# A change to a kernel

A Trainium2 kernel in Tile. Each change is traced through the code before it is run; then its result is given, and at the end why.

## The inputs

From the reference program:

~~~python
D_MODEL = 1024
BATCH = 1
SEQ = 1024
DEPTH = 1
FOX_HEADS = 8
FOX_HEAD_DIM = 128
FOX_WIDTH = FOX_HEADS * FOX_HEAD_DIM
FOX_BLOCK = 128
GDN_HEADS = 8
GDN_HEAD_K = 128
GDN_HEAD_V = 128
GDN_K_WIDTH = GDN_HEADS * GDN_HEAD_K
GDN_V_WIDTH = GDN_HEADS * GDN_HEAD_V
GDN_CONV = 4
GDN_CONV_CH = 2 * GDN_K_WIDTH + GDN_V_WIDTH
GDN_CHUNK = 64
D_FF = 2816
FFN_CONV = 3
EPS = 1e-6
IN_SIZES = (FOX_WIDTH, FOX_WIDTH, FOX_WIDTH, FOX_HEADS,
            GDN_K_WIDTH, GDN_K_WIDTH, GDN_V_WIDTH, GDN_HEADS, GDN_HEADS, GDN_V_WIDTH,
            D_MODEL, D_MODEL)
D_IN = sum(IN_SIZES)
kernel_name = "fox_gdn_parallel_hybrid_convffn"
_drawn_inputs = setup_inputs
def setup_inputs(seed: int = 0) -> dict:
    key = jax.random.key(seed)
    ks = jax.random.split(key, 20)
    L, D = DEPTH, D_MODEL
    nrm = jax.random.normal
    x = nrm(ks[0], (BATCH, SEQ, D), jnp.float32)
    norm_mix = 1.0 + 0.05 * nrm(ks[1], (L, D), jnp.float32)
    w_in = nrm(ks[2], (L, D, D_IN), jnp.float32) * D ** -0.5
    fox_f_bias = 3.0 + 0.5 * nrm(ks[3], (L, FOX_HEADS), jnp.float32)
    gdn_conv_w = nrm(ks[4], (L, GDN_CONV, GDN_CONV_CH), jnp.float32) * GDN_CONV ** -0.5
    gdn_a_log = jnp.log(jax.random.uniform(ks[5], (L, GDN_HEADS), jnp.float32, 1.0, 16.0))
    dt = jnp.exp(jax.random.uniform(ks[6], (L, GDN_HEADS), jnp.float32, math.log(1e-3), math.log(1e-1)))
    gdn_dt_bias = dt + jnp.log(-jnp.expm1(-dt))
    gdn_norm = 1.0 + 0.05 * nrm(ks[7], (L, GDN_HEAD_V), jnp.float32)
    w_branch_fox = nrm(ks[8], (L, FOX_WIDTH, D), jnp.float32) * FOX_WIDTH ** -0.5
    w_branch_gdn = nrm(ks[9], (L, GDN_V_WIDTH, D), jnp.float32) * GDN_V_WIDTH ** -0.5
    w_out = nrm(ks[10], (L, D, D), jnp.float32) * D ** -0.5
    norm_ffn = 1.0 + 0.05 * nrm(ks[11], (L, D), jnp.float32)
    w_up = nrm(ks[12], (L, D, 2 * D_FF), jnp.float32) * D ** -0.5
    ffn_conv_w = nrm(ks[13], (L, FFN_CONV, 2 * D_FF), jnp.float32) * FFN_CONV ** -0.5
    w_down = nrm(ks[14], (L, D_FF, D), jnp.float32) * D_FF ** -0.5
    norm_final = 1.0 + 0.05 * nrm(ks[15], (D,), jnp.float32)
    return {"x": x, "norm_mix": norm_mix, "w_in": w_in, "fox_f_bias": fox_f_bias,
            "gdn_conv_w": gdn_conv_w, "gdn_a_log": gdn_a_log, "gdn_dt_bias": gdn_dt_bias,
            "gdn_norm": gdn_norm, "w_branch_fox": w_branch_fox, "w_branch_gdn": w_branch_gdn,
            "w_out": w_out, "norm_ffn": norm_ffn, "w_up": w_up, "ffn_conv_w": ffn_conv_w,
            "w_down": w_down, "norm_final": norm_final}
def setup_inputs(seed=0):
    import zlib
    import numpy as np
    out = dict(_drawn_inputs(seed))
    spreads = {}
    factors = {'gdn_norm': 3.276}
    for name, (base, spread) in spreads.items():
        noise = np.random.default_rng([zlib.crc32(name.encode()), seed]).standard_normal(out[name].shape)
        drawn = base * np.exp(spread * noise) if base else spread * noise
        out[name] = __import__('jax').numpy.asarray(drawn.astype(out[name].dtype))
    for name, factor in factors.items():
        out[name] = (out[name] * factor).astype(out[name].dtype)
    return out
~~~

## The kernel

This version passes the check below. Parts that the changes do not touch are left out, as marked.

~~~python
from contextlib import ExitStack
import numpy as np
import concourse.bass as bass
import concourse.tile as tile
from concourse import mybir
from concourse.masks import make_identity
F32 = mybir.dt.float32
F32R = mybir.dt.float32r
AF = mybir.ActivationFunctionType
ALU = mybir.AluOpType
AX = mybir.AxisListType
PSUM = bass.MemoryType.PSUM
DRAM = bass.MemoryType.DRAM
P = 128
S = 1024
D = 1024
KD = D // P
NT = S // P
H = 8
NB = S // P
FF = 2816
KF = FF // P
EPS = 1e-6
# ... lines 24 to 30 stand in the diff
    def dump(self, name, ap):
        if name in self.dbg:
            self.nc.sync.dma_start(self.dbg[name], ap)
    def split(self, hi, lo, src, lo_eng=None):
        nc = self.nc
        nc.scalar.copy(hi, src)
        (lo_eng or nc.vector).tensor_tensor(lo, src, hi.bitcast(F32), ALU.subtract)
    def wsplit(self, src):
        nc = self.nc
        wr = self.st.tile([P, 1024], F32, tag="wr", bufs=3, name="wr")
        nc.sync.dma_start(wr, src)
        wh = self.st.tile([P, 1024], F32R, tag="wh", bufs=2, name="wh")
# ... lines 43 to 59 stand in the diff
        nc.gpsimd.tensor_scalar(out, x, float(mul), float(add), op0=ALU.mult, op1=ALU.add)
        n = out.shape[-1]
# ... lines 62 to 67 left out
    def run(self):
        tc = self.tc
        with ExitStack() as ctx:
            self.cp = ctx.enter_context(tc.tile_pool(name="const", bufs=1))
# ... lines 72 to 91 stand in the diff
            with tc.tile_pool(name="yout", bufs=1, reuse_waits="tile") as zp:
                self.z = [zp.tile([P, S], F32, name=f"z{e}") for e in range(KD)]
                self.merge()
                right.close()
                psum.close()
# ... lines 97 to 108 stand in the diff
                self.ffn_down()
                psum.close()
    def constants(self):
# ... lines 112 to 122 left out
        def load(name, shape, src):
            t = cp.tile(shape, F32, name=name)
            nc.scalar.dma_start(t, src)
            return t
        self.nm = load("nm", [P, KD], a["norm_mix"])
        self.nf = load("nf", [P, KD], a["norm_ffn"])
        self.cw = load("cw", [P, 24, 4], a["gdn_conv_w"])
        self.fw = load("fw", [P, 2 * KF, 3], a["ffn_conv_w"])
        self.fb = load("fb", [P, H], a["fox_f_bias"].partition_broadcast(P))
# ... lines 132 to 138 stand in the diff
        nc.scalar.activation(sq, xt, AF.Square, accum_out=ss)
        rs = pool.tile([P, 1], F32, tag=tag + "r", bufs=2, name="nrs")
# ... lines 141 to 171 stand in the diff
                o = ps[:, 0:VGW]
# ... lines 173 to 200 stand in the diff
        tc, nc = self.tc, self.nc
        cp = self.cp
        def tl(name, h=H):
            return cp.tile([P, h, NT], F32, name=name)
# ... lines 205 to 207 left out
        def bc(x, h=H):
            return x.unsqueeze(2).to_broadcast([P, h, NT])
        v = nc.vector
        self.gc, self.egc, self.ngc = tl("gc"), tl("egc"), tl("ngc")
        self.dkl, self.egl, self.beta = tl("dkl"), tl("egl"), tl("beta")
        self.rows_d = self.dr.tile([2 * H * NT, P], F32, name="rows")
        with tc.tile_pool(name="scal", bufs=1) as pool:
# ... lines 215 to 236 left out
            ps = self.ms.tile([P, 512], F32, tag="ms", name="ms")
            nc.tensor.matmul(ps[:, 0:P], self.tri, gf, start=True, stop=True)
            ps2 = self.ms.tile([P, 512], F32, tag="ms", name="ms")
# ... lines 240 to 259 left out
            ps3 = self.ms.tile([P, 512], F32, tag="ms", name="ms")
# ... lines 261 to 271 left out
    def gdn_inputs(self):
        tc, nc, a = self.tc, self.nc, self.a
        dr, cp = self.dr, self.cp
        self.kt_d = [dr.tile([P, S], F32, name=f"ktd{h}") for h in range(H)]
        self.kT_d = [dr.tile([P, S], F32, name=f"kTd{h}") for h in range(H)]
        self.vt_d = [dr.tile([P, S], F32, name=f"vtd{h}") for h in range(H)]
        self.qd_d = [dr.tile([P, S], F32, name=f"qdd{h}") for h in range(H)]
        self.at_d = [dr.tile([P, S], F32, name=f"atd{h}") for h in range(H)]
        self.aq_d = [dr.tile([P, S], F32, name=f"aqd{h}") for h in range(H)]
        sumk = cp.tile([P, H, NB], F32, name="sumk")
# ... lines 282 to 288 stand in the diff
                for s in (1, 2, 3):
                    nc.vector.scalar_tensor_tensor(acc[:, s:], ps[:, :S - s], cw[:, c, 3 - s:4 - s], acc[:, s:],
                                                   op0=ALU.mult, op1=ALU.add)
                th = pool.tile([P, S], F32, tag="th", bufs=2, name="th")
                nc.scalar.activation(th, acc, AF.Tanh, scale=0.5)
                r = pool.tile([P, S], F32, tag=tag, bufs=2, name=tag)
                nc.vector.scalar_tensor_tensor(r, th, 1.0, acc, op0=ALU.add, op1=ALU.mult)
                return r
            def tok(src, dst, ssum):
                for g in range(2):
                    ps = self.ms.tile([P, 512], F32, tag="ms", name="ms")
                    for j in range(4):
                        n = 4 * g + j
                        nc.tensor.transpose(ps[:, j * P:(j + 1) * P], src[:, n * P:(n + 1) * P], self.ident)
                    if dst is not None:
                        nc.vector.tensor_copy(dst[:, g * 512:(g + 1) * 512], ps)
                    if ssum is not None:
                        sq = pool.tile([P, 512], F32, tag="sq", bufs=2, name="sq")
# ... lines 307 to 314 stand in the diff
                dt = pool.tile([P, S], F32, tag="dt", bufs=1, name="dt")
                nc.gpsimd.affine_select(out=gr.rearrange("p (n c) -> p n c", n=NB),
                                        in_=gr.rearrange("p (n c) -> p n c", n=NB),
                                        compare_op=ALU.is_ge, fill=NEG, base=0, pattern=[[0, NB], [1, P]],
                                        channel_multiplier=-1)
# ... lines 320 to 334 stand in the diff
                for src, dst in ((kT, at), (qT, aq)):
                    for g in range(2):
                        ps = self.ms.tile([P, 512], F32, tag="ms", name="ms")
                        for j in range(4):
                            sl = slice((4 * g + j) * P, (4 * g + j + 1) * P)
# ... lines 340 to 350 stand in the diff
        self.rsqrt(rk, sumk, 1.0, 4 * EPS)
        self.rsqrt(self.rq, sumq, 1.0, 4 * EPS)
        nc.vector.tensor_scalar(self.rq, self.rq, QSCALE, None, op0=ALU.mult)
        self.brk, self.brk2, self.kbn = tl("brk"), tl("brk2"), tl("kbn")
        nc.vector.tensor_tensor(self.brk, self.beta, rk, ALU.mult)
        nc.vector.tensor_tensor(self.brk2, self.brk, rk, ALU.mult)
        nc.vector.scalar_tensor_tensor(self.kbn, self.brk2, -1.0, self.egc, op0=ALU.mult, op1=ALU.mult)
        nc.vector.tensor_scalar(self.brk, self.brk, 0.5, None, op0=ALU.mult)
        self.dump("at0", self.at_d[0])
        self.dump("aq0", self.aq_d[0])
        self.dump("kt0", self.kt_d[0])
        self.dump("vt0", self.vt_d[0])
# ... lines 363 to 368 stand in the diff
        nt = ip.tile([P, Q, Q], F32, name="invn")
        y = ip.tile([P, Q, Q], F32, name="invy")
        br = ip.tile([P, Q], F32, name="invb")
        brt = ip.tile([Q, P], F32, name="invbt")
        self.br_d = dr.tile([Q, P], F32, name="brd")
# ... lines 374 to 376 left out
        ps = self.ms.tile([P, 512], F32, tag="ms", name="ms")
# ... lines 378 to 381 left out
        ps2 = self.ms.tile([P, 512], F32, tag="ms", name="ms")
        nc.tensor.matmul(ps2[0:Q, 0:Q], self.ident[:, Q:P], b2, start=True, stop=True)
        nc.vector.tensor_copy(self.brh.rearrange("p h n -> p (h n)"), ps2[0:Q, 0:Q])
        for s in range(2):
            nc.sync.dma_start(br[s * Q:(s + 1) * Q, :], self.br_d[:, s * Q:(s + 1) * Q])
            for h in range(H):
                src = self.at_d[h].rearrange("m (n c) -> n m c", n=NB)
# ... lines 389 to 393 left out
        for r in range(4):
            sl = slice(16 * r, 16 * r + 16)
            nc.vector.tensor_tensor(nt[:, sl], nt[:, sl], br.unsqueeze(1).to_broadcast([P, 16, Q]), ALU.mult)
        yield
        for m in range(Q - 1):
            n, w = m + 1, Q - 1 - m
            tmp = ip.tile([P, 32 * 32], F32, tag="invt", bufs=1, name="invt")
# ... lines 401 to 404 left out
            yield
        nc.sync.dma_start(self.y_d, y)
        for r in range(4):
            sl = slice(16 * r, 16 * r + 16)
            nc.vector.tensor_copy(nt[0:Q, sl, :], y[0:Q, :, sl].rearrange("p i c -> p c i"))
# ... lines 410 to 436 stand in the diff
                nc.gpsimd.affine_select(out=cd.rearrange("p (n c) -> p n c", n=NT),
# ... lines 438 to 450 stand in the diff
                p = pool.tile([P, n], F32, tag=f"p{t}", name=f"p{t}")
                mx = pool.tile([P, 4], F32, tag="mx", bufs=4, name="mx")
                top = NEG
                for lo in range(0, n, w):
                    sp = self.ms.tile([P, 512], F32, tag="ms", name="ms")
                    sl = slice(lo, lo + max(w, 2 * P))
                    o = sp[:, 0:sl.stop - lo]
                    nc.tensor.matmul(o, qh[:, tsl], kh[:, sl], start=True, stop=False)
                    nc.tensor.matmul(o, qh[:, tsl], kl[:, sl], start=False, stop=False)
                    nc.tensor.matmul(o, ql[:, tsl], kh[:, sl], start=False, stop=True)
                    for c0, c1, src in ((lo, min(lo + w, t * P), cr), (max(lo, t * P), lo + w, cd)):
                        if c0 >= c1:
                            continue
                        i = (c0 > lo) + 2 * (lo > 0)
# ... lines 465 to 477 stand in the diff
                    t0 = max(j, 4 * half)
                    off = (t0 - 4 * half) * P
                    tp = self.ms.tile([P, 512], F32, tag="ms", name="ms")
                    for t in range(t0, last + 1):
                        o = (t - 4 * half) * P
                        nc.tensor.transpose(tp[:, o:o + P], pts[t][:, j * P:(j + 1) * P], self.ident)
# ... lines 484 to 528 stand in the diff
                def ld(tag, src, bufs=2):
                    t = pool.tile([P, NB, P], F32, tag=tag, bufs=bufs, name=tag)
                    nc.sync.dma_start(t, view(src))
# ... lines 532 to 539 left out
                xt = pool.tile([P, NB, P], F32, tag="sxt", bufs=2, name="sxt")
# ... lines 541 to 543 left out
                kt = ld("skt", self.kt_d[h])
                kT = ld("skT", self.kT_d[h])
                vb = ld("svt", self.vt_d[h])
                aq = ld("saq", self.aq_d[h])
                qd = ld("sqd", self.qd_d[h])
                gz = pool.tile([P, NB, P], F32, tag="sgz", bufs=1, name="sgz")
# ... lines 550 to 568 stand in the diff
                nc.gpsimd.tensor_tensor(gz, gz, self.gn.unsqueeze(1).to_broadcast([P, NB, P]), ALU.mult)
                yield
                o = pool.tile([P, NB, P], F32, tag="so", bufs=2, name="so")
                sumo = pool.tile([P, NB], F32, tag="sumo", bufs=2, name="sumo")
                st = None
                for n in range(NB):
                    us = self.ms.tile([P, 512], F32, tag="ms", name="ms")
                    r = vb[:, n, :]
                    if n:
                        nc.tensor.matmul(us[:, 0:P], kT[:, n, :], st, start=True, stop=True)
# ... lines 579 to 588 stand in the diff
                        if n:
                            nc.vector.scalar_tensor_tensor(s2, st, self.egl[:, h, n:n + 1], us[:, 2 * P:3 * P],
# ... lines 591 to 601 stand in the diff
                    yield
# ... lines 603 to 607 left out
                nc.vector.scalar_tensor_tensor(rs, rs, 0.5, f, op0=ALU.mult, op1=ALU.mult)
# ... lines 609 to 637 stand in the diff
                    if br == 0:
# ... lines 639 to 642 left out
                    th = pool.tile([P, S], F32R, tag="bh", bufs=KD + 1, name="bh")
                    tl = pool.tile([P, S], F32R, tag="bl", bufs=KD + 1, name="bl")
                    self.split(th, tl, r)
                    bh.append(th)
                    bl.append(tl)
# ... lines 648 to 654 stand in the diff
                        nc.vector.scalar_tensor_tensor(g, g, 1.0, ps, op0=ALU.add, op1=ALU.mult)
                        nc.gpsimd.tensor_tensor(self.z[e], self.z[e], g, ALU.add)
        self.dump("y0", self.z[0])
    def rows_product(self, ps, k, nk, wh, wl, yh, yl):
        nc = self.nc
        for i, o in enumerate(ps):
            tsl = slice(i * P, (i + 1) * P)
            for lhs, w, first, last in ((yh, wh, True, False), (yh, wl, False, False), (yl, wh, False, True)):
                for j in range(2):
# ... lines 664 to 695 stand in the diff
                for s in (1, 2):
                    nc.vector.scalar_tensor_tensor(acc[:, s:], ps[:, :S - s], fw[:, c, 2 - s:3 - s], acc[:, s:],
# ... lines 698 to 706 stand in the diff
        tc, nc, a = self.tc, self.nc, self.a
        with tc.tile_pool(name="down", bufs=1, reuse_waits="tile") as pool:
            nfin = pool.tile([P, D], F32, name="nfin")
            nc.scalar.dma_start(nfin, a["norm_final"].partition_broadcast(P))
            for t0 in (0, 4):
                ps = [self.mm.tile([P, D], F32, tag="mm", name="mm") for _ in range(4)]
                for k in range(KF):
                    wh, wl = self.wsplit(a["w_down"][k])
# ... lines 715 to 721 stand in the diff
                    nc.sync.dma_start(ht, self.h_d[t])
                    nc.vector.tensor_tensor(ht, ps[i], ht, ALU.add)
                    sq = pool.tile([P, D], F32, tag="osq", bufs=1, name="osq")
                    ss = pool.tile([P, 1], F32, tag="oss", bufs=2, name="oss")
                    nc.scalar.activation(sq, ht, AF.Square, accum_out=ss)
# ... lines 727 to 731 left out
def layout(inputs):
# ... lines 733 to 739 left out
    tok = np.concatenate([ff, ga, gb, fv, gz], axis=1)
# ... lines 741 to 777 left out
~~~

## The check

Each version is built for the chip and then run in the instruction-level simulator with its race detector on. The run must end, and the outputs must be finite and agree with the reference within bounds. A version can fail by a data race, a semaphore race, a deadlock, NaN or inf, wrong values, a read of memory that it has not written, or a refusal by the build. The simulator fills memory that was never written with NaN and refuses most reads of bytes that still belong to an earlier tile. Tile gives a tile its slot at its first write; tiles of one tag take their slots in the order in which the code first writes them, while other ready work may be reordered; a deadlock over slots is found when the kernel is built.

## Change 1, to the kernel above

~~~diff
--- before.py
+++ after.py
@@ -24,7 +24,22 @@
 NEG = -1e30
 NVG = 7
 VGW = 296
+FOX_DENSE = [3] * 11 + [11] + [5, 5, 5, 5, 5, 5, 5, 5, 5, 5, 2, 0]
 QSCALE = 128.0 ** -0.5
+def take(gen, n):
+    for _ in range(n):
+        if next(gen, DONE) is DONE:
+            return
+def run(gen):
+    while True:
+        try:
+            next(gen)
+        except StopIteration as e:
+            return e.value
+def finish(gen):
+    for _ in gen:
+        pass
+DONE = object()
 class Block:
     def __init__(self, tc, a, out, dbg=None):
         self.tc, self.nc, self.a, self.out, self.dbg = tc, tc.nc, a, out, dbg or {}
@@ -43,17 +58,19 @@
         wl = self.st.tile([P, 1024], F32R, tag="wl", bufs=2, name="wl")
         self.split(wh, wl, wr, nc.gpsimd)
         return wh, wl
-    def dense(self, src, ah, al, pool):
+    def dense(self, src, ah, al, by_half=False):
         nc = self.nc
         wh, wl = self.wsplit(src)
-        ps = pool.tile([P, 1024], F32, tag="mm", name="mm")
-        for k in range(KD):
-            w_h, w_l = wh[:, k * P:(k + 1) * P], wl[:, k * P:(k + 1) * P]
-            for w, act, first, last in ((w_h, ah, True, False), (w_h, al, False, False), (w_l, ah, False, True)):
-                for j in range(2):
-                    sl = slice(j * 512, (j + 1) * 512)
-                    nc.tensor.matmul(ps[:, sl], w, act[k][:, sl],
-                                     start=(first and k == 0), stop=(last and k == KD - 1))
+        ps = self.mm.tile([P, 1024], F32, tag="mm", name="mm")
+        for halves in (((0,), (1,)) if by_half else ((0, 1),)):
+            for k in range(KD):
+                w_h, w_l = wh[:, k * P:(k + 1) * P], wl[:, k * P:(k + 1) * P]
+                for w, act, first, last in ((w_h, ah, True, False), (w_h, al, False, False), (w_l, ah, False, True)):
+                    for j in halves:
+                        sl = slice(j * 512, (j + 1) * 512)
+                        nc.tensor.matmul(ps[:, sl], w, act[:, k, sl],
+                                         start=(first and k == 0), stop=(last and k == KD - 1))
+                        yield
         return ps
     def rsqrt(self, out, x, mul, add):
         nc = self.nc
@@ -72,20 +89,23 @@
             self.st = ctx.enter_context(tc.tile_pool(name="stream", bufs=2))
             self.dr = ctx.enter_context(tc.tile_pool(name="scratch", bufs=1, space=DRAM))
             self.constants()
+            ctx.enter_context(tc.manual_schedule(engines={mybir.EngineType.PE}))
             psum, right = ExitStack(), ExitStack()
             self.mm = psum.enter_context(tc.tile_pool(name="ps_mm", bufs=2, space=PSUM))
             self.ms = psum.enter_context(tc.tile_pool(name="ps_ms", bufs=4, space=PSUM))
             with tc.tile_pool(name="hn", bufs=1) as hp:
-                self.hnh = [hp.tile([P, S], F32R, name=f"hnh{k}") for k in range(KD)]
-                self.hnl = [hp.tile([P, S], F32R, name=f"hnl{k}") for k in range(KD)]
+                self.hnh = hp.tile([P, KD, S], F32R, name="hnh")
+                self.hnl = hp.tile([P, KD, S], F32R, name="hnl")
                 self.head_in()
                 self.scalars()
-                self.gdn_inputs()
+                self.qk = right.enter_context(tc.tile_pool(name="qk", bufs=1, side="right", reuse_waits="tile"))
+                q, k = self.gdn_inputs()
+                self.gen_gates = self.gates()
                 with tc.tile_pool(name="inv", bufs=1, reuse_waits="tile") as ip:
                     inv = self.inverse(ip)
-                    self.fox(inv)
-                    for _ in inv:
-                        pass
+                    self.fox(inv, q, k)
+                    finish(inv)
+                right.close()
                 yp = right.enter_context(tc.tile_pool(name="ygdn", bufs=1, side="right", reuse_waits="tile"))
                 self.yg = [yp.tile([P, S], F32, name=f"yg{h}") for h in range(H)]
                 self.gdn_scan()
@@ -97,12 +117,12 @@
                 self.mm = psum.enter_context(tc.tile_pool(name="ps_mm2", bufs=3, space=PSUM, reuse_waits="tile"))
                 self.ms = psum.enter_context(tc.tile_pool(name="ps_ms2", bufs=2, space=PSUM, reuse_waits="tile"))
                 hp2 = right.enter_context(tc.tile_pool(name="hn2", bufs=1, side="right", reuse_waits="tile"))
-                self.h2h = [hp2.tile([P, S], F32R, name=f"h2h{k}") for k in range(KD)]
-                self.h2l = [hp2.tile([P, S], F32R, name=f"h2l{k}") for k in range(KD)]
-                self.mix_out()
+                self.h2h = hp2.tile([P, KD, S], F32R, name="h2h")
+                self.h2l = hp2.tile([P, KD, S], F32R, name="h2l")
+                first = self.mix_out()
             with tc.tile_pool(name="hid", bufs=1, reuse_waits="tile") as hp:
                 self.hid = [hp.tile([P, S], F32, name=f"hid{k}") for k in range(KF)]
-                self.ffn_up()
+                self.ffn_up(first)
                 right.close()
                 psum.close()
                 self.mm = psum.enter_context(tc.tile_pool(name="ps_mm3", bufs=4, space=PSUM, reuse_waits="tile"))
@@ -132,7 +152,7 @@
         self.al = load("al", [P, H], a["gdn_a_log"].partition_broadcast(P))
         self.db = load("db", [P, H], a["gdn_dt_bias"].partition_broadcast(P))
         self.gn = load("gn", [P, P], a["gdn_norm"].partition_broadcast(P))
-    def norm_transpose(self, xt, rs_tile, nw, hi, lo, t, pool, ms, tag):
+    def norm_rows(self, xt, pool, tag):
         nc = self.nc
         sq = pool.tile([P, D], F32, tag=tag + "q", bufs=1, name="nsq")
         ss = pool.tile([P, 1], F32, tag=tag + "s", bufs=2, name="nss")
@@ -141,31 +161,35 @@
         self.rsqrt(rs, ss, 1.0 / D, EPS)
         xn = pool.tile([P, D], F32, tag=tag + "n", bufs=2, name="nxn")
         nc.vector.tensor_scalar(xn, xt, rs, None, op0=ALU.mult)
+        return xn
+    def norm_columns(self, xn, nw, hi, lo, t, pool, tag):
+        nc = self.nc
+        tsl = slice(t * P, (t + 1) * P)
         for g in range(2):
-            ps = ms.tile([P, 512], F32, tag="ms", name="ms")
+            ps = self.ms.tile([P, 512], F32, tag="ms", name="ms")
             for j in range(4):
                 k = 4 * g + j
                 nc.tensor.transpose(ps[:, j * P:(j + 1) * P], xn[:, k * P:(k + 1) * P], self.ident)
-            tmp = pool.tile([P, 512], F32, tag=tag + "t", bufs=2, name="ntmp")
-            nc.vector.tensor_tensor(tmp.rearrange("p (k t) -> p k t", k=4), ps.rearrange("p (k t) -> p k t", k=4),
+            tmp = pool.tile([P, 4, P], F32, tag=tag + "t", bufs=2, name="ntmp")
+            nc.vector.tensor_tensor(tmp, ps.rearrange("p (k t) -> p k t", k=4),
                                     nw[:, 4 * g:4 * g + 4].unsqueeze(2).to_broadcast([P, 4, P]), ALU.mult)
-            for j in range(4):
-                k = 4 * g + j
-                sl = slice(t * P, (t + 1) * P)
-                self.split(hi[k][:, sl], lo[k][:, sl], tmp[:, j * P:(j + 1) * P])
+            self.split(hi[:, 4 * g:4 * g + 4, tsl], lo[:, 4 * g:4 * g + 4, tsl], tmp)
+            yield
     def head_in(self):
         tc, nc, a = self.tc, self.nc, self.a
         self.vd = self.dr.tile([S, 2 * D], F32, name="vd")
         self.sm = self.cp.tile([P, NT, 24], F32, name="sm")
         with tc.tile_pool(name="hin", bufs=2) as pool:
-            def wgroup(g):
+            def wload(g):
                 wr = pool.tile([P, KD * VGW], F32, tag="vwr", bufs=2, name="vwr")
                 nc.sync.dma_start(wr, a["w_tok"][g])
+                return wr
+            def wgroup(wr, eng):
                 wh = pool.tile([P, KD * VGW], F32R, tag="vwh", bufs=2, name="vwh")
                 wl = pool.tile([P, KD * VGW], F32R, tag="vwl", bufs=2, name="vwl")
                 for q in range(4):
                     sl = slice(q * 2 * VGW, (q + 1) * 2 * VGW)
-                    self.split(wh[:, sl], wl[:, sl], wr[:, sl], nc.gpsimd)
+                    self.split(wh[:, sl], wl[:, sl], wr[:, sl], eng)
                 return wh, wl
             def rows(g, t, wh, wl):
                 ps = self.ms.tile([P, 512], F32, tag="ms", name="ms")
@@ -173,28 +197,31 @@
                 ts_ = slice(t * P, (t + 1) * P)
                 for k in range(KD):
                     w_h, w_l = wh[:, k * VGW:(k + 1) * VGW], wl[:, k * VGW:(k + 1) * VGW]
-                    nc.tensor.matmul(o, self.hnh[k][:, ts_], w_h, start=(k == 0), stop=False)
-                    nc.tensor.matmul(o, self.hnh[k][:, ts_], w_l, start=False, stop=False)
-                    nc.tensor.matmul(o, self.hnl[k][:, ts_], w_h, start=False, stop=(k == KD - 1))
+                    nc.tensor.matmul(o, self.hnh[:, k, ts_], w_h, start=(k == 0), stop=False)
+                    nc.tensor.matmul(o, self.hnh[:, k, ts_], w_l, start=False, stop=False)
+                    nc.tensor.matmul(o, self.hnl[:, k, ts_], w_h, start=False, stop=(k == KD - 1))
                 ev = pool.tile([P, VGW], F32, tag="vev", bufs=3, name="vev")
-                nc.vector.tensor_copy(ev, o)
+                nc.scalar.copy(ev, o)
                 lo = 0
                 if g == 0:
                     nc.vector.tensor_copy(self.sm[:, t, :], ev[:, 0:24])
                     lo = 24
                 c0 = g * VGW + lo - 24
                 nc.sync.dma_start(self.vd[ts_, c0:c0 + VGW - lo], ev[:, lo:VGW])
-            xts = []
+            xn = []
             for t in range(NT):
                 xt = pool.tile([P, D], F32, tag="x", bufs=3, name="xt")
                 nc.sync.dma_start(xt, a["x"][t * P:(t + 1) * P, :])
-                xts.append(xt)
                 if t == 0:
-                    w0 = wgroup(0)
-                self.norm_transpose(xt, None, self.nm, self.hnh, self.hnl, t, pool, self.ms, "x")
-                rows(0, t, *w0)
+                    wr = wload(0)
+                    w0 = wgroup(wr, nc.vector)
+                xn.append(self.norm_rows(xt, pool, "x"))
+                finish(self.norm_columns(xn[t], self.nm, self.hnh, self.hnl, t, pool, "x"))
+                if t:
+                    rows(0, t - 1, *w0)
+            rows(0, NT - 1, *w0)
             for g in range(1, NVG):
-                w = wgroup(g)
+                w = wgroup(wload(g), nc.gpsimd)
                 for t in range(NT):
                     rows(g, t, *w)
     def scalars(self):
@@ -282,7 +309,7 @@
         sumq = cp.tile([P, H, NB], F32, name="sumq")
         with tc.tile_pool(name="gin", bufs=2, reuse_waits="tile") as pool:
             def conv_silu(c, tag):
-                ps = self.dense(a["w_gdn"][c], self.hnh, self.hnl, self.mm)
+                ps = yield from self.dense(a["w_gdn"][c], self.hnh, self.hnl)
                 acc = pool.tile([P, S], F32, tag="acc", bufs=2, name="acc")
                 cw = self.cw
                 nc.scalar.activation(acc, ps, AF.Copy, scale=cw[:, c, 3:4])
@@ -307,8 +334,14 @@
                         nc.scalar.activation(sq, ps, AF.Square)
                         nc.vector.tensor_reduce(ssum[:, 4 * g:4 * g + 4], sq.rearrange("p (n d) -> p n d", n=4),
                                                 axis=AX.X, op=ALU.add)
-            for h in range(H):
-                qT = conv_silu(h, "qT")
+                    yield
+            def head(h):
+                qT = yield from conv_silu(h, "qT")
+                kT = yield from conv_silu(H + h, "kT")
+                vT = yield from conv_silu(2 * H + h, "vT")
+                return products(h, qT, kT, vT)
+            def products(h, qT, kT, vT):
+                nc.sync.dma_start(self.kT_d[h], kT)
                 gr = self.row(pool, h, "gr", 1)
                 eg = pool.tile([P, S], F32, tag="eg", bufs=1, name="eg")
                 nc.scalar.activation(eg, gr, AF.Exp)
@@ -320,15 +353,12 @@
                 for n in range(NB):
                     sl = slice(n * P, (n + 1) * P)
                     nc.scalar.activation(dt[:, sl], gr[:, sl], AF.Exp, bias=self.ngc[:, h, n:n + 1])
-                kT = conv_silu(H + h, "kT")
-                nc.sync.dma_start(self.kT_d[h], kT)
-                tok(qT, None, sumq[:, h])
                 qd = pool.tile([P, S], F32, tag="qd", bufs=1, name="qd")
                 nc.gpsimd.tensor_tensor(qd, qT, eg, ALU.mult)
                 nc.sync.dma_start(self.qd_d[h], qd)
-                vT = conv_silu(2 * H + h, "vT")
+                yield from tok(qT, None, sumq[:, h])
                 kt = pool.tile([P, S], F32, tag="kt", bufs=1, name="kt")
-                tok(kT, kt, sumk[:, h])
+                yield from tok(kT, kt, sumk[:, h])
                 nc.sync.dma_start(self.kt_d[h], kt)
                 at = pool.tile([P, S], F32, tag="at", bufs=1, name="at")
                 aq = pool.tile([P, S], F32, tag="aq", bufs=1, name="aq")
@@ -340,11 +370,28 @@
                             nc.tensor.matmul(ps[:, j * P:(j + 1) * P], kT[:, sl], src[:, sl], start=True, stop=True)
                         sl = slice(g * 512, (g + 1) * 512)
                         nc.vector.tensor_tensor(dst[:, sl], ps, dt[:, sl], ALU.mult)
+                        yield
                 nc.sync.dma_start(self.at_d[h], at)
                 nc.sync.dma_start(self.aq_d[h], aq)
                 vt = pool.tile([P, S], F32, tag="vt", bufs=1, name="vt")
-                tok(vT, vt, None)
+                yield from tok(vT, vt, None)
                 nc.sync.dma_start(self.vt_d[h], vt)
+            def capture(gen, box):
+                box.append((yield from gen))
+            rest = iter(())
+            for h in range(H):
+                box = []
+                for i, _ in enumerate(capture(head(h), box)):
+                    if i % 13 == 12:
+                        take(rest, 1)
+                finish(rest)
+                rest = box[0]
+            box = []
+            for load in (self.query, self.keys):
+                for i, _ in enumerate(capture(load(0), box)):
+                    if i % 9 == 8:
+                        take(rest, 1)
+            finish(rest)
         def tl(name):
             return cp.tile([P, H, NB], F32, name=name)
         rk, self.rq = tl("rk"), tl("rq")
@@ -363,6 +410,7 @@
         self.dump("qd0", self.qd_d[0])
         self.dump("rk", rk)
         self.dump("rq", self.rq)
+        return box
     def inverse(self, ip):
         tc, nc, dr = self.tc, self.nc, self.dr
         Q = 64
@@ -410,27 +458,34 @@
         nc.sync.dma_start(self.x_d, nt[0:Q])
         yield
         self.dump("yd", self.y_d)
-    def fox(self, inv):
+    def query(self, h):
+        nc, pool = self.nc, self.qk
+        ps = yield from self.dense(self.a["w_fox"][h], self.hnh, self.hnl)
+        qh = pool.tile([P, S], F32R, tag="qh", name="qh")
+        ql = pool.tile([P, S], F32R, tag="ql", name="ql")
+        nc.scalar.activation(qh, ps, AF.Copy, scale=QSCALE)
+        nc.vector.scalar_tensor_tensor(ql, ps, QSCALE, qh.bitcast(F32), op0=ALU.mult, op1=ALU.subtract)
+        return qh, ql
+    def keys(self, h):
+        pool = self.qk
+        ps = yield from self.dense(self.a["w_fox"][H + h], self.hnh, self.hnl)
+        kh = pool.tile([P, S], F32R, tag="kh", name="kh")
+        kl = pool.tile([P, S], F32R, tag="kl", name="kl")
+        self.split(kh, kl, ps)
+        return kh, kl
+    def gates(self):
+        nc = self.nc
+        self.gt_d = [self.dr.tile([P, S], F32, name=f"gtd{e}") for e in range(2 * KD)]
+        for e in range(2 * KD):
+            ps = yield from self.dense(self.a["w_gate"][e], self.hnh, self.hnl)
+            g = self.st.tile([P, S], F32, tag="gt", bufs=1, name="gt")
+            nc.scalar.activation(g, ps, AF.Tanh, scale=0.5)
+            nc.sync.dma_start(self.gt_d[e], g)
+    def fox(self, inv, q, k):
         tc, nc, a = self.tc, self.nc, self.a
         self.yf_d = [self.dr.tile([P, S], F32, name=f"yfd{h}") for h in range(H)]
         next(inv)
-        def pull(n):
-            for _ in range(n):
-                next(inv, None)
         with tc.tile_pool(name="fox", bufs=1, reuse_waits="tile") as pool:
-            def query(h):
-                ps = self.dense(a["w_fox"][h], self.hnh, self.hnl, self.mm)
-                qh = pool.tile([P, S], F32R, tag="qh", name="qh")
-                ql = pool.tile([P, S], F32R, tag="ql", name="ql")
-                nc.scalar.activation(qh, ps, AF.Copy, scale=QSCALE)
-                nc.vector.scalar_tensor_tensor(ql, ps, QSCALE, qh.bitcast(F32), op0=ALU.mult, op1=ALU.subtract)
-                return qh, ql
-            def keys(h):
-                ps = self.dense(a["w_fox"][H + h], self.hnh, self.hnl, self.mm)
-                kh = pool.tile([P, S], F32R, tag="kh", name="kh")
-                kl = pool.tile([P, S], F32R, tag="kl", name="kl")
-                self.split(kh, kl, ps)
-                return kh, kl
             def values(h):
                 cr = self.row(pool, H + h, "cr", 1)
                 cd = pool.tile([P, S], F32, tag="cd", name="cd")
@@ -438,13 +493,15 @@
                                         in_=cr.rearrange("p (n c) -> p n c", n=NT),
                                         compare_op=ALU.is_ge, fill=NEG, base=0, pattern=[[0, NT], [-1, P]],
                                         channel_multiplier=1)
-                vr = pool.tile([P, NT, P], F32, tag="vr", name="vr")
+                vr = self.st.tile([P, NT, P], F32, tag="wr", bufs=3, name="vr")
                 nc.sync.dma_start(vr, self.vd[:, h * P:(h + 1) * P].rearrange("(t p) d -> p t d", p=P))
                 vh = pool.tile([P, NT, P], F32R, tag="vh", name="vh")
                 vl = pool.tile([P, NT, P], F32R, tag="vl", name="vl")
                 self.split(vh, vl, vr, nc.gpsimd)
-                return cr, cd, vr, vh, vl
-            def probs(t, qh, ql, kh, kl, cr, cd):
+                vf = pool.tile([P, 2, P], F32, tag="vf", name="vf")
+                nc.gpsimd.tensor_copy(vf, vr[:, 3::4, :])
+                return cr, cd, vf, vh, vl
+            def probs(t, pts, qh, ql, kh, kl, cr, cd):
                 n = (t + 1) * P
                 tsl = slice(t * P, n)
                 w = n if t < 4 else n // 2
@@ -465,13 +522,14 @@
                         nc.vector.tensor_tensor_reduce(p[:, c0:c1], sp[:, c0 - lo:c1 - lo], src[:, c0:c1], 1.0, top,
                                                        ALU.add, ALU.max, mx[:, i:i + 1])
                         top = mx[:, i:i + 1]
+                    yield
                 mm = pool.tile([P, 2], F32, tag="mm", bufs=4, name="mm")
                 nc.vector.tensor_scalar(mm[:, 0:1], top, -1.0, None, op0=ALU.mult)
                 nc.scalar.activation(p, p, AF.Exp, bias=mm[:, 0:1], accum_out=mm[:, 1:2])
                 nc.vector.reciprocal(mm[:, 1:2], mm[:, 1:2])
                 nc.vector.tensor_scalar(p, p, mm[:, 1:2], None, op0=ALU.mult)
-                return p
-            def attend(h, half, pts, vr, vh, vl):
+                pts.append(p)
+            def attend(h, half, pts, vf, vh, vl):
                 yps = self.ms.tile([P, 512], F32, tag="ms", name="ms")
                 last = 4 * half + 3
                 for j in range(last + 1):
@@ -484,45 +542,50 @@
                     if j == last:
                         pf = pool.tile([P, P], F32, tag="pf", bufs=2, name="pf")
                         nc.scalar.copy(pf, tp[:, off:])
-                        nc.tensor.matmul(yps[:, off:], vr[:, j, :], pf, start=False, stop=True)
-                        continue
+                        yield
+                        nc.tensor.matmul(yps[:, off:], vf[:, half, :], pf, start=False, stop=True)
+                        break
                     ph = pool.tile([P, 512], F32R, tag="ph", bufs=2, name="ph")
                     pl = pool.tile([P, 512], F32R, tag="pl", bufs=2, name="pl")
                     self.split(ph[:, off:], pl[:, off:], tp[:, off:])
+                    yield
                     nc.tensor.matmul(yps[:, off:], vh[:, j, :], ph[:, off:], start=(j == 0), stop=False)
                     nc.tensor.matmul(yps[:, off:], vh[:, j, :], pl[:, off:], start=False, stop=False)
                     nc.tensor.matmul(yps[:, off:], vl[:, j, :], ph[:, off:], start=False, stop=False)
                 ye = pool.tile([P, 512], F32, tag="ye", bufs=2, name="ye")
                 nc.scalar.copy(ye, yps)
                 nc.sync.dma_start(self.yf_d[h][:, half * 512:(half + 1) * 512], ye)
-            q, k = query(0), keys(0)
-            for h in range(H):
-                cr, cd, vr, vh, vl = values(h)
+            def head(h):
+                cr, cd, vf, vh, vl = values(h)
                 pts = []
                 for t in range(NT):
-                    pts.append(probs(t, *q, *k, cr, cd))
-                    pull(1)
+                    yield from probs(t, pts, *q, *k, cr, cd)
+                    take(inv, 1)
                 for half in range(2):
-                    if h + 1 < H:
-                        if half == 0:
-                            q = query(h + 1)
-                        else:
-                            k = keys(h + 1)
-                    attend(h, half, pts, vr, vh, vl)
+                    for i, _ in enumerate(attend(h, half, pts, vf, vh, vl)):
+                        if i % 3 == 2:
+                            take(inv, 1)
+                        yield
+            def beside(h, box):
+                if h + 1 == H:
+                    yield from self.gen_gates
+                else:
+                    for load in (self.query, self.keys):
+                        box.append((yield from load(h + 1)))
+            for h in range(H):
+                box = []
+                dense = beside(h, box)
+                for i, _ in enumerate(head(h)):
+                    take(dense, FOX_DENSE[i])
+                if h + 1 < H:
+                    finish(dense)
+                    q, k = box
         self.dump("yf0", self.yf_d[0])
         self.dump("yf7", self.yf_d[7])
     def gdn_scan(self):
         tc, nc, a = self.tc, self.nc, self.a
         Q = 64
-        self.gt_d = [self.dr.tile([P, S], F32, name=f"gtd{e}") for e in range(16)]
         with tc.tile_pool(name="scan", bufs=1, reuse_waits="tile") as pool:
-            def gates():
-                for e in range(16):
-                    ps = self.dense(a["w_gate"][e], self.hnh, self.hnl, self.mm)
-                    g = pool.tile([P, S], F32, tag="gt", bufs=1, name="gt")
-                    nc.scalar.activation(g, ps, AF.Tanh, scale=0.5)
-                    nc.sync.dma_start(self.gt_d[e], g)
-                    yield
             def view(t):
                 return t.rearrange("p (n c) -> p n c", n=NB)
             def head(h):
@@ -550,19 +613,19 @@
                 nc.sync.dma_start(gz, self.vd[:, D + h * P:D + (h + 1) * P].rearrange("(t p) d -> p t d", p=P))
                 def bc(x, n=P):
                     return x[:, h, :].unsqueeze(2).to_broadcast([x.shape[0], NB, n])
+                nc.gpsimd.tensor_tensor(vb, vb, bc(self.brk), ALU.mult)
+                nc.gpsimd.tensor_tensor(kt, kt, bc(self.dkl), ALU.mult)
                 ps = self.ms.tile([P, 512], F32, tag="ms", name="ms")
                 for n in range(NB):
                     nc.tensor.matmul(ps[0:Q, n * Q:(n + 1) * Q], at[:, n, :], x11[:, n, :], start=True, stop=True)
                 u1 = pool.tile([Q, NB, Q], F32, tag="su1", bufs=1, name="su1")
                 nc.vector.tensor_tensor(u1, ps[0:Q].rearrange("p (n c) -> p n c", n=NB), bc(self.brh, Q), ALU.mult)
+                yield
                 ps = self.ms.tile([P, 512], F32, tag="ms", name="ms")
                 for n in range(NB):
                     nc.tensor.matmul(ps[0:Q, n * Q:(n + 1) * Q], u1[:, n, :], x22[:, n, :], start=True, stop=True)
                 nc.vector.tensor_scalar(xt[0:Q, :, Q:P], ps[0:Q].rearrange("p (n c) -> p n c", n=NB), -1.0, None,
                                         op0=ALU.mult)
-                yield
-                nc.gpsimd.tensor_tensor(vb, vb, bc(self.brk), ALU.mult)
-                nc.gpsimd.tensor_tensor(kt, kt, bc(self.dkl), ALU.mult)
                 th = pool.tile([P, NB, P], F32, tag="so", bufs=2, name="sth")
                 nc.scalar.activation(th, gz, AF.Tanh, scale=0.5)
                 nc.vector.scalar_tensor_tensor(gz, th, 1.0, gz, op0=ALU.add, op1=ALU.mult)
@@ -579,10 +642,14 @@
                         r = pool.tile([P, P], F32, tag="sr", bufs=2, name="sr")
                         nc.vector.scalar_tensor_tensor(r, us[:, 0:P], self.kbn[:, h, n:n + 1], vb[:, n, :],
                                                        op0=ALU.mult, op1=ALU.add)
+                        yield
                     nc.tensor.matmul(us[:, P:2 * P], xt[:, n, :], r, start=True, stop=True)
                     u = pool.tile([P, P], F32, tag="su", bufs=2, name="su")
                     nc.scalar.copy(u, us[:, P:2 * P])
-                    s2 = None
+                    op = self.ms.tile([P, 512], F32, tag="ms", name="ms")
+                    if n:
+                        nc.tensor.matmul(op[:, 0:P], qd[:, n, :], st, start=True, stop=False)
+                    yield
                     if n < NB - 1:
                         nc.tensor.matmul(us[:, 2 * P:3 * P], kt[:, n, :], u, start=True, stop=True)
                         s2 = pool.tile([P, P], F32, tag="ss", bufs=3, name="ss")
@@ -591,11 +658,8 @@
                                                            op0=ALU.mult, op1=ALU.add)
                         else:
                             nc.vector.tensor_copy(s2, us[:, 2 * P:3 * P])
-                    op = self.ms.tile([P, 512], F32, tag="ms", name="ms")
-                    if n:
-                        nc.tensor.matmul(op[:, 0:P], qd[:, n, :], st, start=True, stop=False)
+                        st = s2
                     nc.tensor.matmul(op[:, 0:P], aq[:, n, :], u, start=(n == 0), stop=True)
-                    st = s2
                     nc.vector.tensor_copy(o[:, n, :], op[:, 0:P])
                     jk = pool.tile([P, P], F32, tag="sjk", bufs=1, name="sjk")
                     nc.scalar.activation(jk, op[:, 0:P], AF.Square, accum_out=sumo[:, n:n + 1])
@@ -609,29 +673,36 @@
                 nc.gpsimd.tensor_tensor(o, o, rs.unsqueeze(2).to_broadcast([P, NB, P]), ALU.mult)
                 nc.vector.tensor_tensor(o, o, gz, ALU.mult)
                 outs.append((h, o))
-            def finish():
+            def columns():
+                if not outs:
+                    return
                 h, o = outs.pop(0)
                 for g in range(2):
                     ps = self.ms.tile([P, 512], F32, tag="ms", name="ms")
                     for j in range(4):
                         nc.tensor.transpose(ps[:, j * P:(j + 1) * P], o[:, 4 * g + j, :], self.ident)
                     nc.scalar.copy(self.yg[h][:, g * 512:(g + 1) * 512], ps)
+                    yield
             outs = []
-            gen = gates()
             for h in range(H):
+                prev = columns()
                 for i, _ in enumerate(head(h)):
-                    if i % 6 == 2:
-                        next(gen, None)
-                    if i == 3 and h:
-                        finish()
-            for _ in gen:
-                pass
-            finish()
+                    take(self.gen_gates, 3)
+                    if i in (6, 8):
+                        take(prev, 1)
+                finish(prev)
+            finish(self.gen_gates)
+            finish(columns())
         self.dump("yg0", self.yg[0])
         self.dump("yg7", self.yg[7])
     def merge(self):
         tc, nc, a = self.tc, self.nc, self.a
         with tc.tile_pool(name="br", bufs=1, reuse_waits="tile") as pool:
+            class Cols:
+                def __init__(self, tiles):
+                    self.t = tiles
+                def __getitem__(self, i):
+                    return self.t[i[1]][:, i[2]]
             for br in range(2):
                 bh, bl = [], []
                 for k in range(KD):
@@ -648,7 +719,7 @@
                 for e in range(KD):
                     g = pool.tile([P, S], F32, tag="g", bufs=2, name="g")
                     nc.sync.dma_start(g, self.gt_d[8 * br + e])
-                    ps = self.dense(a["w_branch"][8 * br + e], bh, bl, self.mm)
+                    ps = run(self.dense(a["w_branch"][8 * br + e], Cols(bh), Cols(bl)))
                     if br == 0:
                         nc.vector.scalar_tensor_tensor(self.z[e], g, 1.0, ps, op0=ALU.add, op1=ALU.mult)
                     else:
@@ -664,32 +735,48 @@
                     sl = slice(j * 512, (j + 1) * 512)
                     nc.tensor.matmul(o[:, sl], lhs[:, tsl], w[:, sl],
                                      start=(first and k == 0), stop=(last and k == nk - 1))
+            yield
     def mix_out(self):
         tc, nc, a = self.tc, self.nc, self.a
         self.h_d = [self.dr.tile([P, D], F32, name=f"hd{t}") for t in range(NT)]
         with tc.tile_pool(name="mo", bufs=1, reuse_waits="tile") as pool:
-            for t0, n in ((0, 3), (3, 3), (6, 2)):
-                ps = [self.mm.tile([P, D], F32, tag="mm", name="mm") for _ in range(n)]
+            def products(t0, n, ps):
                 for k in range(KD):
                     wh, wl = self.wsplit(a["w_out"][k])
                     yh = pool.tile([P, 3 * P], F32R, tag="yh", bufs=2, name="yh")
                     yl = pool.tile([P, 3 * P], F32R, tag="yl", bufs=2, name="yl")
                     self.split(yh[:, :n * P], yl[:, :n * P], self.z[k][:, t0 * P:(t0 + n) * P])
-                    self.rows_product(ps, k, KD, wh, wl, yh, yl)
-                for i in range(n):
-                    t = t0 + i
-                    xt = pool.tile([P, D], F32, tag="xr", bufs=2, name="xr")
-                    nc.sync.dma_start(xt, a["x"][t * P:(t + 1) * P, :])
-                    ht = pool.tile([P, D], F32, tag="ht", bufs=2, name="ht")
-                    nc.vector.scalar_tensor_tensor(ht, ps[i], 0.5, xt, op0=ALU.mult, op1=ALU.add)
-                    nc.sync.dma_start(self.h_d[t], ht)
-                    self.norm_transpose(ht, None, self.nf, self.h2h, self.h2l, t, pool, self.ms, "h")
-        self.dump("h0", self.h_d[0])
-    def ffn_up(self):
+                    yield from self.rows_product(ps, k, KD, wh, wl, yh, yl)
+            def rows(t, ps):
+                xt = pool.tile([P, D], F32, tag="xr", bufs=2, name="xr")
+                nc.sync.dma_start(xt, a["x"][t * P:(t + 1) * P, :])
+                ht = pool.tile([P, D], F32, tag="ht", bufs=2, name="ht")
+                nc.vector.scalar_tensor_tensor(ht, ps, 0.5, xt, op0=ALU.mult, op1=ALU.add)
+                nc.sync.dma_start(self.h_d[t], ht)
+                return self.norm_columns(self.norm_rows(ht, pool, "h"), self.nf, self.h2h, self.h2l, t, pool, "h")
+            rest = []
+            for t0, n in ((0, 3), (3, 3), (6, 2)):
+                ps = [self.mm.tile([P, D], F32, tag="mm", name="mm") for _ in range(n)]
+                for i, _ in enumerate(products(t0, n, ps)):
+                    if i >= 3 and i % 2 and rest:
+                        if next(rest[0], DONE) is DONE:
+                            rest.pop(0)
+                for r in rest:
+                    finish(r)
+                rest = [rows(t0 + i, ps[i]) for i in range(n)]
+            first = [self.dense(a["w_up"][c], self.h2h, self.h2l, True) for c in range(2)]
+            take(first[0], 24)
+            for r in rest:
+                take(first[1], 4)
+                take(r, 1)
+                take(first[1], 8)
+                finish(r)
+            return first
+    def ffn_up(self, first):
         tc, nc, a = self.tc, self.nc, self.a
         with tc.tile_pool(name="up", bufs=1, reuse_waits="tile") as pool:
-            def conv(c):
-                ps = self.dense(a["w_up"][c], self.h2h, self.h2l, self.mm)
+            def conv(c, dense):
+                ps = run(dense)
                 fw = self.fw
                 acc = pool.tile([P, S], F32, tag="fa", bufs=3, name="fa")
                 nc.scalar.activation(acc, ps, AF.Copy, scale=fw[:, c, 2:3])
@@ -698,9 +785,9 @@
                                                    op0=ALU.mult, op1=ALU.add)
                 return acc
             for f in range(KF):
-                g = conv(2 * f)
+                g, u = (conv(c, first[c] if f == 0 else self.dense(a["w_up"][c], self.h2h, self.h2l))
+                        for c in (2 * f, 2 * f + 1))
                 nc.scalar.activation(g, g, AF.Silu)
-                u = conv(2 * f + 1)
                 nc.vector.tensor_tensor(self.hid[f], g, u, ALU.mult)
         self.dump("hid0", self.hid[0])
     def ffn_down(self):
@@ -715,7 +802,7 @@
                     yh = pool.tile([P, 512], F32R, tag="yh", bufs=3, name="yh")
                     yl = pool.tile([P, 512], F32R, tag="yl", bufs=3, name="yl")
                     self.split(yh, yl, self.hid[k][:, t0 * P:t0 * P + 512])
-                    self.rows_product(ps, k, KF, wh, wl, yh, yl)
+                    finish(self.rows_product(ps, k, KF, wh, wl, yh, yl))
                 for i in range(4):
                     t = t0 + i
                     ht = pool.tile([P, D], F32, tag="hr", bufs=4, name="hr")
~~~

### Trace

1. Hunks in order.
 - Helpers `take`, `run`, `finish`, `DONE`, and table `FOX_DENSE`.
 - `dense` becomes a generator, one yield per matmul, with `by_half`; PSUM tag `mm`, stream tags `wr/wh/wl`.
 - The run body: PE manual schedule, `hnh/hnl` and `h2h/h2l` merged into `[P, KD, S]`, pool `qk`, `gen_gates`.
 - The norm is split into `norm_rows` and `norm_columns`; `head_in` trails `rows` by one t.
 - `gdn_inputs`: `head(h)` then `products`, interleaved; q and k of fox head 0 are loaded there.
 - `query`, `keys`, `gates` become methods; gates write `gt_d[e]` through tag `gt` in the stream pool.
 - `fox`: `vr` on tag `wr`, new `vf`, `beside` feeding dense work.
 - `gdn_scan`: reordering, `columns`, gates pulled from `self.gen_gates`.
 - `merge`: `Cols` wrapper. `mix_out`, `ffn_up`: early w_up halves.

2. `dense` with `by_half=False`: 8 k × 3 products × 2 halves = 48 yields. The `mm` tile is 1024 fp32, two banks; half j owns bank j, and `start=(first and k == 0)` fires once per bank. The Trainium skill's PSUM page states that `first_mm` clears bits over the one 2 KiB bank, so interleaved halves do not disturb each other. With `by_half=True` the yields are 24 for half 0, then 24 for half 1. Closed.

3. `norm_columns`: `tmp` is `[P, 4, P]`; `hi[:, 4 * g:4 * g + 4, tsl]` is `[P, 4, P]`; shapes agree. `rows(0, t - 1, *w0)` reads token tile t-1, already written, and `rows(0, NT - 1, *w0)` ends the run. Tag "xn" has 2 buffers and each xn is consumed in its own trip. Fine.

4. `gdn_inputs` counts. `head(h)` gives 144 yields; `i % 13 == 12` pulls at 12, 25, ..., 142, which is 11 pulls. `products` yields 2 + 2 + 4 + 2 = 10, so the eleventh pull runs it out, and `finish(rest)` covers it anyway. At most two heads' `qT/kT/vT` live, with 2 buffers. The tail: 48 yields per load, pulls at 8, 17, 26, 35, 44, five each, ten in all, then finish. `box` receives query's pair, then keys' pair; `q, k = self.gdn_inputs()` unpacks two. Does `box` hold the wrong object? No: it is reset to `[]` before the tail.

5. `fox`, heads 0 to 6. `head(h)` yields: probs t<4 one each, t≥4 two each, 12; attend half 0 four, half 1 eight; 24 in all. `FOX_DENSE` has 11 + 1 + 12 = 24 entries, sum 33 + 11 + 50 + 2 = 96 = 2 × 48. Is `qh` (one buffer) overwritten too early? After i=11 the sum is 44; query's evacuation is emitted at i=12, when the count passes 48. The last probs matmuls precede the yield at i=11, so every read of the old `qh` comes first. `kh` is evacuated in `finish(dense)`, after all probs. Sound. `vr[:, 3::4, :]` gives blocks 3 and 7, matching `last` for half 0 and 1.

6. `fox`, head 7. `beside(7, box)` runs `yield from self.gen_gates`. `take(dense, FOX_DENSE[i])` pulls 96 yields. `gates` has 16 × 48 = 768, so pull 96 suspends inside e=1, at the last yield of its `dense`; only e=0 has reached `nc.sync.dma_start(self.gt_d[e], g)`. `if h + 1 < H:` is false, so nothing drains it here. What becomes of the half-used `dense`?

7. `dense` is a plain local of `fox`; no nested function names it, and `box`, `head` and `values` do not hold it. When `fox` returns, its last reference goes. Python finalises a suspended generator by closing it, and closing one suspended in `yield from` closes the inner generator too. The inner generator is the very object `self.gen_gates`. The attribute stays alive, but the generator is finished; `gates` and `self.dense` have no handler that would resume.

8. Does something later rebuild it? `self.gen_gates = self.gates()` occurs once, before `fox`. In `gdn_scan`, `take(self.gen_gates, 3)` calls `next(gen, DONE)`, gets `DONE` at once and returns silently; `finish(self.gen_gates)` loops zero times. Gates 1 to 15 are therefore never emitted, and gate 1's tanh and store are missing too. The old `gates()` was local to `gdn_scan` and fully drained.

9. Consumers: `merge` does `nc.sync.dma_start(g, self.gt_d[8 * br + e])` for br 0..1, e 0..7, that is `gt_d[0]` to `gt_d[15]`. Index 0 has a writer; index 1, the second trip, has none, nor has any later one. Those DRAM tiles exist by name from `gates`, but no instruction writes them; they never meet a first write. The load reads never-written memory; were it let through, its NaN would reach `self.z[e]` by `scalar_tensor_tensor(self.z[e], g, 1.0, ps, ...)`.

10. `gdn_scan` body: `st = s2` now sits inside `if n < NB - 1`, and the `qd` product uses the old `st` before it, as it must. `op` has its own ms tile. `columns` is pulled at 6 and 8, then finished. No fault.

11. `mix_out`: three `rows` calls run eagerly with xn tag "hn" at 2 buffers, so xn of the third waits for the first's transposes. Those come at pulls i=3 and 5 of the next products, whose matmuls need the weight splits, z splits and `ht` reads, not that xn; no cycle. `take(first[0], 24)` reads tokens 0..511 only, from t=0..3, done. `first[1]` gets 4 + 8 per row over two rows, 24, still half 0. Two `wh` slots serve two suspended products.

12. Weighing: the counts, slots and banks hold. The certain fault is the closed `gen_gates`, independent of schedule: fifteen gate tiles are read with no writer. The forecast is a read of unwritten memory, met in `merge` on its second trip or at an earlier check on the same read; NaN is the runner-up name for the same fault.

Verdict before the run: it reads memory that it has not written, or goes out of bounds (chance of passing: 5 in 100).

### Result

The version produced NaN or inf.

~~~text
NonfiniteError: gtd1_7553 has 131072 nan elements, 100%
~~~

## Trying a fix

Steps 6 to 8 found this fault: `gtd1_7553` is gate tile 1, and its 131072 NaN elements are all 128 × 1024 of it. The repair can leave `self.gen_gates` suspended but open when `beside` is finalised; only `beside` delegates to a generator needed later.

~~~diff
--- before.py
+++ after.py
@@ -569,5 +569,6 @@
             def beside(h, box):
                 if h + 1 == H:
-                    yield from self.gen_gates
+                    for _ in self.gen_gates:
+                        yield
                 else:
                     for load in (self.query, self.keys):
~~~

A `for` loop does not pass the close of `beside` on to the generator it iterates, and the attribute keeps that generator alive. `gdn_scan` then resumes gate 1 at its tanh and drains the remaining 672 matmuls of 768. New are gate matmuls between scan matmuls, with `mm`, `wr`, `wh`, `wl` and `gt` slots in use there; none waits on a scan tile. The failing run already built the scan's own slots; a hidden second fault could lie in that mixture, in values not yet compared, or in the code that the stopped run did not reach. Chance of passing: 90 in 100.

The patched version passed the check.

The pass confirms that `gdn_scan` can resume the suspended gate 1 and store all the later gate tiles without a deadlock or a race under this check. The patch cures the fault: it adds no wait and gives up neither the shared `gen_gates` nor its overlap with head 7. Not proven are the other hunks, which no run tested alone, and behaviour on a chip, where the patched version was not run.

## Why change 1 failed

The rule is Python's, applied to the code: closing a generator that is suspended in `yield from` closes the inner one too, while a `for` loop only drops its own reference, so an inner generator that something else still holds stays open. `finish(dense)` stands under `if h + 1 < H:`, so only the wrapper of head 7 is dropped unfinished. Before the change, `gates()` was created and drained inside `gdn_scan`. A chip would be harmed too: the stores are absent from the program, so `merge` would read whatever those DRAM bytes hold (not run).

The trace in hindsight. Steps 6 to 9 decided it: 96 pulls, a stop inside gate 1, the close passed inward, and `gt_d[1]` as the first tile without a writer.

Step 12 is false in "The forecast is a read of unwritten memory", with NaN put second: the message reports NaN, not a refused read. Step 8 is false in "Gates 1 to 15 are therefore never emitted": gate 1's 48 matmuls were emitted; its tanh and store, and all of gates 2 to 15, were not.

The recounts of 24 table entries, 11 pulls per head and 10 in the tail agree. The patched version's pass shows that no second fault in the other hunks fails this check.

To carry over. When a change shares one generator between two phases and the first reaches it through a `yield from` wrapper that is left unfinished, check whether dropping the wrapper closes the shared generator, and whether the later `next(gen, DONE)` would hide that.
